# A change to a kernel

A Trainium2 kernel in Tile. Each change is traced through the code before it is run; then its result is given, and at the end why.

## The inputs

From the reference program:

~~~python
D_MODEL = 1024
BATCH = 1
SEQ = 2048
DEPTH = 1
D_MIX = D_MODEL
DN_WIDTH = D_MIX // 2
DN_HEADS = 4
DN_HEAD_DIM = DN_WIDTH // DN_HEADS
CONV_K = 4
DN_CHUNK = 64
SGU_WIDTH = D_MIX - DN_WIDTH
SGU_GROUPS = 4
SGU_GROUP_DIM = SGU_WIDTH // SGU_GROUPS
SGU_CHUNK = 128
IN_COLS = 4 * DN_WIDTH + 2 * DN_HEADS + 2 * SGU_WIDTH
MOE_GROUPS = 8
EXPERTS_PER_GROUP = 8
N_EXPERTS = MOE_GROUPS * EXPERTS_PER_GROUP
TOP_K = 2
D_EXPERT = D_MODEL // 2
MOE_BLOCK = 128
DEEPNORM_ALPHA = (2.0 * DEPTH) ** 0.25
DEEPNORM_BETA = (8.0 * DEPTH) ** -0.25
LN_EPS = 1e-5
RMS_EPS = 1e-6
kernel_name = "hybrid_deltanet_sgu_hmoe_deepnorm"
_first_inputs = setup_inputs
_narrow_inputs = setup_inputs
~~~

The reference program's inputs, by name, type and shape:

~~~text
x: float32 [1, 2048, 1024]
w_in: float32 [1, 1024, 3080]
conv_w: float32 [1, 4, 1536]
a_log: float32 [1, 4]
dt_bias: float32 [1, 4]
dn_norm_w: float32 [1, 128]
sgu_ln_g: float32 [1, 512]
sgu_ln_b: float32 [1, 512]
w_spatial: float32 [1, 4, 128, 128]
b_spatial: float32 [1, 4, 128]
w_out: float32 [1, 1024, 1024]
ln1_g: float32 [1, 1024]
ln1_b: float32 [1, 1024]
w_router_group: float32 [1, 1024, 8]
b_router_group: float32 [1, 8]
w_router_expert: float32 [1, 1024, 64]
b_router_expert: float32 [1, 64]
w_gate: float32 [1, 64, 1024, 512]
w_up: float32 [1, 64, 1024, 512]
w_down: float32 [1, 64, 512, 1024]
ln2_g: float32 [1, 1024]
ln2_b: float32 [1, 1024]
~~~

## The kernel

This version passes the check below. Parts that the changes do not touch are left out, as marked.

~~~python
import math
from contextlib import ExitStack
import numpy as np
import concourse.bass as bass
import concourse.tile as tile
from concourse import mybir
from concourse.masks import make_identity
F32 = mybir.dt.float32
FR = mybir.dt.float32r
BF = mybir.dt.bfloat16
I32 = mybir.dt.int32
U32 = mybir.dt.uint32
AF = mybir.ActivationFunctionType
OP = mybir.AluOpType
AX = mybir.AxisListType
PSUM = bass.MemoryType.PSUM
P = 128
D = 1024
S = 2048
NT = S // P
CH = 512
NCH = S // CH
TPC = CH // P
H = 4
KD = D // P
NE = 64
DE = 512
ALPHA = 2.0 ** 0.25
LN_EPS = 1e-5
RMS_EPS = 1e-6
SENT = 4096
GW = 344
def bc(ap, shape):
    return ap.to_broadcast(shape)
class K:
    def __init__(self, tc, ins, out, scr):
        self.tc, self.nc, self.i, self.out, self.scr = tc, tc.nc, ins, out, scr
    def split(self, hi, lo, src):
        nc = self.nc
        nc.scalar.activation(hi, src, AF.Copy)
        nc.vector.tensor_tensor(lo, src, hi.bitcast(F32), OP.subtract)
    def mm3(self, out, xh, xl, wh, wl, start, stop):
        nc = self.nc
        nc.tensor.matmul(out, xh, wh, start=start, stop=False)
        nc.tensor.matmul(out, xh, wl, start=False, stop=False)
        nc.tensor.matmul(out, xl, wh, start=False, stop=stop)
    def consts(self, pool):
        nc = self.nc
        self.ident = pool.tile([P, P], F32, name="ident")
        make_identity(nc, self.ident)
        self.half = pool.tile([P, 16], F32, name="half")
        nc.vector.memset(self.half, -0.5)
    def rpow(self, out, in_, w):
        self.nc.gpsimd.tensor_tensor(out, in_, self.half[:, :w], OP.pow)
    def phase1(self, ctx):
        tc, nc, I = self.tc, self.nc, self.i
        cp = ctx.enter_context(tc.tile_pool(name="p1c", bufs=1))
        xp = ctx.enter_context(tc.tile_pool(name="p1x", bufs=4))
        wp = ctx.enter_context(tc.tile_pool(name="p1w", bufs=3))
        fp = ctx.enter_context(tc.tile_pool(name="p1f", bufs=4))
        tp = ctx.enter_context(tc.tile_pool(name="p1t", bufs=2))
        sp = ctx.enter_context(tc.tile_pool(name="p1s", bufs=3))
        psb = ctx.enter_context(tc.tile_pool(name="p1pb", bufs=4, space=PSUM))
        psd = ctx.enter_context(tc.tile_pool(name="p1pd", bufs=4, space=PSUM))
        ident = self.ident
        ones = cp.tile([P, P], F32, name="ones")
        nc.vector.memset(ones, 1.0)
        tri = cp.tile([P, P], F32, name="tri")
        nc.gpsimd.affine_select(tri, ones, pattern=[[1, P]], compare_op=OP.is_ge, fill=0.0,
                                base=0, channel_multiplier=-1)
        gts = cp.tile([P, P], F32, name="gts")
# ... lines 72 to 76 left out
        for l in rng[1:]:
            b = 1 << l
            t = cp.tile([P, P], F32, name=f"blk{b}")
# ... lines 80 to 89 left out
        for l in rng:
            b = 1 << l
            t = cp.tile([P, P], F32, name=f"bm{b}")
# ... lines 93 to 98 left out
        bm1T = cp.tile([P, P], F32, name="bm1T")
        nc.vector.tensor_tensor(bm1T, blk[2], ident, OP.subtract)
        nc.vector.tensor_tensor(bm1T, bm1T, bm[1], OP.subtract)
        convw = cp.tile([P, 12, 4], F32, name="convw")
        nc.sync.dma_start(convw, I["conv_w"])
        wsT = cp.tile([P, H, P], F32, name="wsT")
# ... lines 105 to 107 left out
        bsp = cp.tile([P, H, P], F32, name="bsp")
        nc.sync.dma_start(bsp.rearrange("p g t -> p (g t)"), I["b_sp"].partition_broadcast(P))
        lng = cp.tile([P, 512], F32, name="lng")
        nc.sync.dma_start(lng, I["sgu_g"].partition_broadcast(P))
        lnb = cp.tile([P, 512], F32, name="lnb")
        nc.sync.dma_start(lnb, I["sgu_b"].partition_broadcast(P))
        dnw = cp.tile([P, P], F32, name="dnw")
        nc.sync.dma_start(dnw, I["dn_w"].partition_broadcast(P))
        alog = cp.tile([P, H], F32, name="alog")
        nc.sync.dma_start(alog, I["a_log"].partition_broadcast(P))
        dtb = cp.tile([P, H], F32, name="dtb")
        nc.sync.dma_start(dtb, I["dt_b"].partition_broadcast(P))
        nc.scalar.activation(alog, alog, AF.Exp)
        carry = cp.tile([P, 12, 3], F32, name="carry")
        nc.vector.memset(carry, 0.0)
        St = [cp.tile([P, H, P], F32, name=f"S{z}") for z in range(2)]
        nc.vector.memset(St[0], 0.0)
        state = 0
        for c in range(NCH):
            xh, xl = [], []
            for q in range(4):
                r = wp.tile([P, 1032], F32, tag="raw", name="xr")
                rv = r[:, :1024].rearrange("p (k t) -> p k t", k=2)
                nc.sync.dma_start(rv, I["xT"][c, :, 2 * q:2 * q + 2, :])
                a = xp.tile([P, 2, CH], FR, tag="xh", name="xh")
                b = xp.tile([P, 2, CH], FR, tag="xl", name="xl")
                self.split(a, b, rv)
                xh.append(a), xl.append(b)
            def xsl(t, k, sl):
                return t[k // 2][:, k % 2, sl]
            zs = [fp.tile([P, 512], F32, tag="zs", name="zs") for _ in range(TPC)]
            vg = [fp.tile([P, 512], F32, tag="vg", name="vg", bufs=4) for _ in range(TPC)]
            ba = sp.tile([P, TPC, 8], F32, tag="ba", name="ba", bufs=1)
            for g in (2, 1, 0):
                ps = [psb.tile([P, 512], F32, tag="big", name="pz") for _ in range(TPC)]
                for k0, k1 in ((0, 3), (3, 6), (6, 8)):
                    n = k1 - k0
                    r = wp.tile([P, 1032], F32, tag="raw", name="wr")
                    hi = wp.tile([P, 1032], FR, tag="hi", bufs=2, name="whi")
                    lo = wp.tile([P, 1032], FR, tag="lo", bufs=2, name="wlo")
# ... lines 148 to 165 left out
            W = TPC * H
            sh = [P, TPC, H]
            g3 = sp.tile(sh, F32, tag="g3", name="g3", bufs=1)
            ab = sp.tile(sh, F32, tag="gab", name="gab", bufs=1)
            mx = sp.tile(sh, F32, tag="gmx", name="gmx", bufs=1)
            be = sp.tile(sh, F32, tag="be", name="be", bufs=1)
            bsq = sp.tile(sh, F32, tag="bsq", name="bsq", bufs=2)
# ... lines 173 to 183 left out
            pg = psd.tile([P, 512], F32, tag="dn", name="pg")
# ... lines 185 to 188 left out
            eg = sp.tile([P, 3, TPC, H], F32, tag="eg", name="eg", bufs=2)
# ... lines 190 to 192 left out
            for t in range(TPC):
                gm = tp.tile([P, H, P], F32, tag="ta", bufs=5, name="gm")
                nc.vector.tensor_tensor(gm, bc(tri.unsqueeze(1), [P, H, P]), bc(g3[:, t, :].unsqueeze(2), [P, H, P]), OP.mult)
                pd = psd.tile([P, 512], F32, tag="dn", name="pd")
                nc.tensor.matmul(pd, gts, gm.rearrange("p h i -> p (h i)"), start=True, stop=True)
                d = fp.tile([P, H, P], F32, tag="dec", name="dec")
# ... lines 199 to 202 left out
            def mtile(m, fin):
                r = wp.tile([P, 1032], F32, tag="raw", name="wr2")
                hi = wp.tile([P, 1032], FR, tag="hi", bufs=2, name="whi2")
                lo = wp.tile([P, 1032], FR, tag="lo", bufs=2, name="wlo2")
                nc.sync.dma_start(r[:, :1024].rearrange("p (k n) -> p k n", k=KD), I["w_q"][m])
                self.split(hi[:, :1024], lo[:, :1024], r[:, :1024])
                ps = psb.tile([P, 512], F32, tag="big", name="pm")
                for k in range(KD):
                    ws = slice(k * P, (k + 1) * P)
                    self.mm3(ps, hi[:, ws], lo[:, ws], xsl(xh, k, slice(0, CH)), xsl(xl, k, slice(0, CH)),
                             k == 0, k == KD - 1)
                if m >= 12:
                    nc.scalar.activation(fin, ps, AF.Gelu_apprx_tanh)
                    return
                pj = tp.tile([P, CH + 3], F32, tag="pj", name="pj")
                nc.scalar.activation(pj[:, 3:], ps, AF.Copy)
                nc.gpsimd.tensor_copy(pj[:, :3], carry[:, m, :])
                nc.gpsimd.tensor_copy(carry[:, m, :], pj[:, CH:])
                acc = tp.tile([P, CH], F32, tag="acc", name="acc")
                nc.vector.tensor_scalar(acc, pj[:, 0:CH], convw[:, m, 0:1], None, op0=OP.mult)
                for j in range(1, 4):
                    nc.vector.scalar_tensor_tensor(acc, pj[:, j:j + CH], convw[:, m, j:j + 1], acc, OP.mult, OP.add)
                nc.scalar.activation(fin, acc, AF.Silu)
            def toktr(src, t):
                pt = psd.tile([P, H, P], F32, tag="dn", name="ptr")
                for h in range(H):
                    nc.tensor.transpose(pt[:, h, :], src[h][:, t * P:(t + 1) * P], ident)
                return pt
            def sumsq(pt, out4):
                sq = tp.tile([P, H, P], F32, tag="ta", bufs=5, name="sq")
                nc.scalar.activation(sq, pt, AF.Square)
                nc.vector.tensor_reduce(out4, sq, AX.X, OP.add)
            hs = [fp.tile([P, CH], F32, tag="kv", name="kT", bufs=6) for _ in range(H)]
# ... lines 236 to 238 left out
            for t in range(TPC):
                pt = toktr(hs, t)
                rk = sp.tile([P, H], F32, tag="rk", name="rk")
                sumsq(pt, rk)
                nc.vector.tensor_scalar(rk, rk, RMS_EPS, None, op0=OP.add)
                self.rpow(rk, rk, H)
                nc.vector.tensor_tensor(rk, rk, bsq[:, t, :], OP.mult)
                kk = fp.tile([P, H, P], F32, tag="kt", name="kt")
                nc.vector.tensor_tensor(kk, pt, bc(rk.unsqueeze(2), [P, H, P]), OP.mult)
                kt.append(kk)
                p2 = psd.tile([P, H, P], F32, tag="dn", name="p2")
                for h in range(H):
                    nc.tensor.transpose(p2[:, h, :], kk[:, h, :], ident)
                kT = fp.tile([P, H, P], F32, tag="ktT", name="ktT")
                nc.scalar.activation(kT, p2, AF.Copy)
                ktT.append(kT)
            hs = [fp.tile([P, CH], F32, tag="kv", name="vT", bufs=6) for _ in range(H)]
# ... lines 256 to 258 left out
            for t in range(TPC):
                pt = toktr(hs, t)
                v = fp.tile([P, H, P], F32, tag="vb", name="vb")
                nc.vector.tensor_tensor(v, pt, bc(bsq[:, t, :].unsqueeze(2), [P, H, P]), OP.mult)
                vb.append(v)
            qT = [fp.tile([P, CH], F32, tag="qT", name="qT") for _ in range(H)]
            for h in range(H):
                mtile(8 + h, qT[h])
            rq = sp.tile([P, TPC, H], F32, tag="rq", name="rq", bufs=2)
# ... lines 268 to 273 left out
            uT = fp.tile([P, H, CH], F32, tag="uT", name="uT", bufs=1)
            for h in range(H):
                mtile(12 + h, uT[:, h, :])
            for t in range(TPC):
                mv = sp.tile([P, H, 2], F32, tag="mv", name="mv")
                for g in range(H):
                    st = sp.tile([P, 6], F32, tag="st", name="st")
                    nc.vector.bn_stats(st, vg[t][:, g * P:(g + 1) * P])
                    nc.vector.bn_aggr(mv[:, g, :], st)
                rs = sp.tile([P, H], F32, tag="rs", name="rs")
                nc.vector.tensor_scalar(rs, mv[:, :, 1], LN_EPS, None, op0=OP.add)
                self.rpow(rs, rs, H)
                vn = tp.tile([P, H, P], F32, tag="ta", bufs=5, name="vn")
# ... lines 287 to 292 left out
                pm = psd.tile([P, H, P], F32, tag="dn", name="pmx")
                for g in range(H):
                    nc.tensor.matmul(pm[:, g, :], vn[:, g, :], wsT[:, g, :], start=True, stop=True)
                yt = tp.tile([P, H, P], F32, tag="ta", bufs=5, name="yts")
                nc.vector.tensor_tensor(yt, pm, bsp, OP.add)
                nc.vector.tensor_tensor(yt, yt, uT[:, :, t * P:(t + 1) * P], OP.mult)
                nc.sync.dma_start(self.scr["yT"][c, :, 4:8, t * P:(t + 1) * P], yt)
            for t in range(TPC):
                tsl = slice(t * P, (t + 1) * P)
                hb = [P, H, P]
                def mask(m):
                    return bc(m.unsqueeze(1), hb)
                nc.gpsimd.tensor_tensor(zs[t].rearrange("p (h d) -> p h d", h=H),
                                        zs[t].rearrange("p (h d) -> p h d", h=H), mask(dnw), OP.mult)
                pk = psd.tile(hb, F32, tag="dn", name="pk")
                for h in range(H):
                    nc.tensor.matmul(pk[:, h, :], ktT[t][:, h, :], ktT[t][:, h, :], start=True, stop=True)
                G = tp.tile(hb, F32, tag="G", bufs=1, name="G")
                nc.scalar.activation(G, pk, AF.Copy)
                X = tp.tile(hb, F32, tag="X", name="X")
                nc.vector.tensor_tensor(X, G, mask(bm1T), OP.mult)
                nc.vector.tensor_tensor(X, mask(ident), X, OP.subtract)
                Y = tp.tile(hb, F32, tag="Y", name="Y")
# ... lines 316 to 318 left out
                while b < P:
                    B = tp.tile(hb, F32, tag="B", bufs=1, name="B")
                    nc.gpsimd.tensor_tensor(B, G, mask(bm[b]), OP.mult)
                    p1 = psd.tile(hb, F32, tag="dn", name="pq")
                    for h in range(H):
                        nc.tensor.matmul(p1[:, h, :], B[:, h, :], X[:, h, :], start=True, stop=True)
                    Q = tp.tile(hb, F32, tag="Q", bufs=1, name="Q")
                    nc.scalar.activation(Q, p1, AF.Copy)
                    p2 = psd.tile(hb, F32, tag="dn", name="pxq")
                    for h in range(H):
                        nc.tensor.matmul(p2[:, h, :], Y[:, h, :], Q[:, h, :], start=True, stop=True)
                    X2 = tp.tile(hb, F32, tag="X", name="X2")
                    nc.vector.tensor_tensor(X2, X, p2, OP.subtract)
                    X = X2
                    b *= 2
                    if b < P:
                        p3 = psd.tile(hb, F32, tag="dn", name="py")
                        for h in range(H):
                            nc.tensor.transpose(p3[:, h, :], X[:, h, :], ident)
                        Y = tp.tile(hb, F32, tag="Y", name="Y2")
                        nc.scalar.activation(Y, p3, AF.Copy)
                T = tp.tile(hb, F32, tag="T", bufs=1, name="T")
                nc.vector.tensor_tensor(T, X, dec[t], OP.mult)
                pa = psd.tile(hb, F32, tag="dn", name="pa")
                for h in range(H):
                    nc.tensor.matmul(pa[:, h, :], ktT[t][:, h, :], qT[h][:, tsl], start=True, stop=True)
                at = tp.tile(hb, F32, tag="at", bufs=1, name="at")
                nc.vector.tensor_tensor(at, pa, dec[t], OP.mult)
                S0, S1 = St[state], St[1 - state]
                state = 1 - state
                pp = psd.tile(hb, F32, tag="dn", name="pp")
                for h in range(H):
                    nc.tensor.matmul(pp[:, h, :], ktT[t][:, h, :], S0[:, h, :], start=True, stop=True)
                R = tp.tile(hb, F32, tag="R", bufs=1, name="R")
                nc.vector.tensor_tensor(R, pp, bc(eg[:, 0, t, :].unsqueeze(2), hb), OP.mult)
                nc.vector.tensor_tensor(R, vb[t], R, OP.subtract)
                pv = psd.tile(hb, F32, tag="dn", name="pv")
                for h in range(H):
                    nc.tensor.matmul(pv[:, h, :], T[:, h, :], R[:, h, :], start=True, stop=True)
                V = tp.tile(hb, F32, tag="V", bufs=1, name="V")
                nc.scalar.activation(V, pv, AF.Copy)
                k2 = tp.tile(hb, F32, tag="ta", bufs=5, name="k2")
                nc.gpsimd.tensor_tensor(k2, kt[t], bc(eg[:, 1, t, :].unsqueeze(2), hb), OP.mult)
                pS = psd.tile(hb, F32, tag="dn", name="pS")
                for h in range(H):
                    nc.tensor.matmul(pS[:, h, :], k2[:, h, :], V[:, h, :], start=True, stop=True)
                for h in range(H):
                    nc.vector.scalar_tensor_tensor(S1[:, h, :], S0[:, h, :], eg[:, 2, t, h:h + 1], pS[:, h, :],
                                                   OP.mult, OP.add)
                po = psd.tile(hb, F32, tag="dn", name="po")
                for h in range(H):
                    nc.tensor.matmul(po[:, h, :], qT[h][:, tsl], S0[:, h, :], start=True, stop=True)
                o = tp.tile(hb, F32, tag="o", bufs=1, name="o")
                nc.vector.tensor_tensor(o, po, bc(eg[:, 0, t, :].unsqueeze(2), hb), OP.mult)
                p4 = psd.tile(hb, F32, tag="dn", name="p4")
                for h in range(H):
                    nc.tensor.matmul(p4[:, h, :], at[:, h, :], V[:, h, :], start=True, stop=True)
                nc.vector.tensor_tensor(o, o, p4, OP.add)
                nc.vector.tensor_tensor(o, o, bc(rq[:, t, :].unsqueeze(2), hb), OP.mult)
                ro = sp.tile([P, H], F32, tag="ro", name="ro")
# ... lines 379 to 384 left out
                py = psd.tile(hb, F32, tag="dn", name="pyt")
                for h in range(H):
                    nc.tensor.transpose(py[:, h, :], o[:, h, :], ident)
                yt = tp.tile(hb, F32, tag="ta", bufs=5, name="ytd")
                nc.scalar.activation(yt, py, AF.Copy)
                nc.sync.dma_start(self.scr["yT"][c, :, 0:4, tsl], yt)
    def phase2(self, ctx, keep):
        tc, nc, I = self.tc, self.nc, self.i
        cp = ctx.enter_context(tc.tile_pool(name="p2c", bufs=1))
        wp = ctx.enter_context(tc.tile_pool(name="p2w", bufs=3))
        yp = ctx.enter_context(tc.tile_pool(name="p2y", bufs=5))
        tp = ctx.enter_context(tc.tile_pool(name="p2t", bufs=2))
        sp = ctx.enter_context(tc.tile_pool(name="p2s", bufs=2))
        psb = ctx.enter_context(tc.tile_pool(name="p2pb", bufs=4, space=PSUM))
        psd = ctx.enter_context(tc.tile_pool(name="p2pd", bufs=4, space=PSUM))
        ident = self.ident
        tab = self.scr["tab"]
        fill = cp.tile([P, 2048], I32, name="fill")
        nc.gpsimd.memset(fill, SENT)
        tv = tab.rearrange("(p r) c -> p (r c)", p=P)
        for z in range(2):
            nc.sync.dma_start(tv[:, z * 2048:(z + 1) * 2048], fill)
        zero = cp.tile([P, 4 * D], F32, name="zero")
        nc.gpsimd.memset(zero, 0.0)
        for z in range(4):
            nc.sync.dma_start(self.scr["part"][z * 512:(z + 1) * 512, :].rearrange("(p r) c -> p (r c)", p=P), zero)
        g1 = cp.tile([P, D], F32, name="g1")
        nc.sync.dma_start(g1, I["ln1_g"].partition_broadcast(P))
        b1 = cp.tile([P, D], F32, name="b1")
        nc.sync.dma_start(b1, I["ln1_b"].partition_broadcast(P))
        wr = cp.tile([P, KD, 72], F32, name="wr")
        nc.sync.dma_start(wr, I["w_r"])
        br = cp.tile([72, 1], F32, name="br")
        nc.sync.dma_start(br, I["b_r"])
        io64 = cp.tile([P, NE], F32, name="io64")
        nc.gpsimd.iota(io64, pattern=[[1, NE]], base=0, channel_multiplier=0, allow_small_or_imprecise_dtypes=True)
        tok = cp.tile([P, NT], I32, name="tok")
        nc.gpsimd.iota(tok, pattern=[[P, NT]], base=0, channel_multiplier=1)
        tokm = cp.tile([P, NT], F32, name="tokm")
        nc.gpsimd.iota(tokm, pattern=[[P, NT]], base=-SENT, channel_multiplier=1, allow_small_or_imprecise_dtypes=True)
        onesb = cp.tile([P, P], BF, name="onesb")
        nc.vector.memset(onesb, 1.0)
        lts = cp.tile([P, P], BF, name="lts")
        nc.gpsimd.affine_select(lts, onesb, pattern=[[1, P]], compare_op=OP.is_gt, fill=0.0,
                                base=0, channel_multiplier=-1)
        eacc = cp.tile([P, NE], BF, name="eacc")
        nc.vector.memset(eacc, 0.0)
        woh, wol = [], []
        for k in range(KD):
            r = wp.tile([P, D], F32, tag="raw", name="wor")
            nc.sync.dma_start(r, I["w_out"][:, k, :])
            a = cp.tile([P, D], FR, name=f"woh{k}")
            b = cp.tile([P, D], FR, name=f"wol{k}")
            self.split(a, b, r)
            woh.append(a), wol.append(b)
        for c in range(NCH):
            yh, yl = [], []
            for q in range(4):
                r = wp.tile([P, 2, CH], F32, tag="raw", name="yr")
                nc.sync.dma_start(r, self.scr["yT"][c, :, 2 * q:2 * q + 2, :])
                a = yp.tile([P, 2, CH], FR, tag="yh", name="yh")
                b = yp.tile([P, 2, CH], FR, tag="yl", name="yl")
                self.split(a, b, r)
                yh.append(a), yl.append(b)
            hT = tp.tile([P, KD, CH], F32, tag="hT", name="hT", bufs=1)
            for t in range(TPC):
                tt = c * TPC + t
                xr = tp.tile([P, D], F32, tag="xr", name="xr2")
                nc.sync.dma_start(xr, I["x"][tt * P:(tt + 1) * P, :])
                st = sp.tile([P, 2, 6], F32, tag="st", name="st2")
                for z in range(2):
                    zz = slice(z * 512, (z + 1) * 512)
                    ps = psb.tile([P, 512], F32, tag="big", name="pout")
                    for k in range(KD):
                        ks = (slice(None), k % 2, slice(t * P, (t + 1) * P))
                        self.mm3(ps, yh[k // 2][ks], yl[k // 2][ks], woh[k][:, zz], wol[k][:, zz], k == 0, k == KD - 1)
                    nc.vector.scalar_tensor_tensor(xr[:, zz], xr[:, zz], ALPHA, ps, OP.mult, OP.add)
                    nc.vector.bn_stats(st[:, z, :], xr[:, zz])
                mv = sp.tile([P, 2], F32, tag="mv", name="mv2")
                nc.vector.bn_aggr(mv, st)
                rs = sp.tile([P, 1], F32, tag="rs", name="rs2")
                nc.vector.tensor_scalar(rs, mv[:, 1:2], LN_EPS, None, op0=OP.add)
                self.rpow(rs, rs, 1)
                hh = tp.tile([P, D], F32, tag="hh", name="hh")
                nc.vector.tensor_scalar(hh, xr, mv[:, 0:1], rs, op0=OP.subtract, op1=OP.mult)
                nc.gpsimd.tensor_tensor(hh, hh, g1, OP.mult)
                nc.vector.tensor_tensor(hh, hh, b1, OP.add)
                nc.sync.dma_start(self.scr["h"][tt * P:(tt + 1) * P, :], hh)
                for z in range(2):
                    pt = psd.tile([P, 4, P], F32, tag="tr", name="pt")
                    for k in range(4):
                        nc.tensor.transpose(pt[:, k, :], hh[:, (4 * z + k) * P:(4 * z + k + 1) * P], ident)
                    nc.scalar.activation(hT[:, 4 * z:4 * z + 4, t * P:(t + 1) * P], pt, AF.Copy)
            pl = psd.tile([72, CH], F32, tag="tr", name="pl")
            for k in range(KD):
                nc.tensor.matmul(pl, wr[:, k, :], hT[:, k, :], start=k == 0, stop=k == KD - 1)
            lT = tp.tile([72, CH], F32, tag="lT", name="lT", bufs=1)
            nc.scalar.activation(lT, pl, AF.Identity, bias=br)
            pt = psd.tile([P, TPC, 72], F32, tag="tr", name="plt")
            for t in range(TPC):
                nc.tensor.transpose(pt[:, t, :], lT[:, t * P:(t + 1) * P], ident[:72, :72])
            lg = sp.tile([P, TPC, 72], F32, tag="lg", name="lg")
            nc.scalar.activation(lg, pt, AF.Copy)
            self.route(c, lg, sp, psd, io64, tok, tokm, onesb, lts, eacc)
        pc = psd.tile([P, NE], F32, tag="tr", name="pc")
        nc.tensor.matmul(pc, onesb, eacc, start=True, stop=True)
        nc.vector.tensor_scalar(keep["nb"], pc[0:1, :], 127.0, None, op0=OP.add)
        nc.vector.tensor_scalar(keep["nb"], keep["nb"], 7, None, op0=OP.arith_shift_right)
        nc.sync.dma_start(keep["slots"], tab[0:P * NE, :].rearrange("(p e) c -> p e c", e=NE))
    def route(self, c, lg, sp, psd, io64, tok, tokm, onesb, lts, eacc):
        nc = self.nc
        T = TPC
        def s3(n, tag, dt=F32):
            return sp.tile([P, T, n], dt, tag=tag, name=tag)
# ... lines 499 to 508 left out
        nc.scalar.activation(ex, ex, AF.Exp)
        pg = s3(1, "pg")
        nc.vector.tensor_reduce(pg, ex, AX.X, OP.add)
        nc.vector.reciprocal(pg, pg)
        wm = s3(64, "wm")
        for t in range(T):
# ... lines 515 to 527 left out
        r = s3(1, "r")
        nc.vector.tensor_scalar(r, d, 1.0, None, op0=OP.add)
        nc.vector.reciprocal(r, r)
        nc.vector.tensor_tensor(w2[:, :, 0:1], r, pg, OP.mult)
        nc.vector.tensor_tensor(w2[:, :, 1:2], d, w2[:, :, 0:1], OP.mult)
        ee = s3(2, "ee")
        nc.vector.tensor_copy(ee, ei[:, :, 0:2])
        nc.vector.scalar_tensor_tensor(ee, bc(gf, [P, T, 2]), 8.0, ee, OP.mult, OP.add)
        E1, E2, EB = s3(64, "E1"), s3(64, "E2"), s3(64, "EB", BF)
        ib = bc(io64.unsqueeze(1), [P, T, NE])
        nc.vector.tensor_tensor(E1, ib, bc(ee[:, :, 0:1], [P, T, NE]), OP.is_equal)
        nc.vector.tensor_tensor(E2, ib, bc(ee[:, :, 1:2], [P, T, NE]), OP.is_equal)
        nc.vector.tensor_tensor(EB, E1, E2, OP.add)
        pp = psd.tile([P, T, NE], F32, tag="tr", name="pp2")
        for t in range(T):
            nc.tensor.matmul(pp[:, t, :], lts, EB[:, t, :], start=True, stop=False)
            nc.tensor.matmul(pp[:, t, :], onesb, eacc, start=False, stop=True)
            nc.vector.tensor_tensor(eacc, eacc, EB[:, t, :], OP.add)
        po = s3(2, "po")
# ... lines 547 to 556 left out
        rec = sp.tile([P, T, 2, 4], I32, tag="rec", name="rec")
        nc.vector.tensor_copy(rec[:, :, :, 0], bc(tok[:, c * T:(c + 1) * T].unsqueeze(2), [P, T, 2]))
        nc.vector.tensor_copy(rec[:, :, :, 1].bitcast(F32), w2)
        for j in range(2):
            nc.vector.tensor_scalar(rec[:, :, j, 2:4:1], cf if j == 0 else cf[:, :, ::-1], float(SENT), None, op0=OP.add)
        for t in range(T):
            for j in range(2):
                nc.gpsimd.indirect_dma_start(
                    out=self.scr["tab"], out_offset=bass.IndirectOffsetOnAxis(ap=row[:, t, j:j + 1].bitcast(U32), axis=0),
                    in_=rec[:, t, j, :], in_offset=None)
    def phase3(self, ctx, keep):
        tc, nc, I = self.tc, self.nc, self.i
        cp = ctx.enter_context(tc.tile_pool(name="p3c", bufs=1))
        rp = ctx.enter_context(tc.tile_pool(name="p3r", bufs=24))
        wp = ctx.enter_context(tc.tile_pool(name="p3w", bufs=3))
        tp = ctx.enter_context(tc.tile_pool(name="p3t", bufs=2))
        sp = ctx.enter_context(tc.tile_pool(name="p3s", bufs=4))
        ps_g = ctx.enter_context(tc.tile_pool(name="p3pg", bufs=4, space=PSUM))
        ps_d = ctx.enter_context(tc.tile_pool(name="p3pd", bufs=2, space=PSUM))
        ps_t = ctx.enter_context(tc.tile_pool(name="p3pt", bufs=2, space=PSUM))
        ident = self.ident
        slots, nb = keep["slots"], keep["nb"]
        g2 = cp.tile([P, D], F32, name="g2")
        nc.sync.dma_start(g2, I["ln2_g"].partition_broadcast(P))
        b2 = cp.tile([P, D], F32, name="b2")
        nc.sync.dma_start(b2, I["ln2_b"].partition_broadcast(P))
        XG = [cp.tile([P, D], F32, name=f"XG{z}") for z in range(2)]
        for z in range(2):
            nc.gpsimd.memset(XG[z], 0.0)
        rowb = cp.tile([P, 1], I32, name="rowb")
        nc.gpsimd.iota(rowb, pattern=[[0, 1]], base=0, channel_multiplier=NE)
        rowi = cp.tile([P, 1], I32, name="rowi")
        def ioff(ap):
            return bass.IndirectOffsetOnAxis(ap=ap.bitcast(U32), axis=0)
        def load(e):
            ws = []
            for k in range(12):
                r = rp.tile([P, D], F32, tag="raw", name="er")
                nc.sync.dma_start(r, I["w_e"][e, :, k, :])
                ws.append(r)
            return ws
        def gather(xg, idx, split):
            nc.gpsimd.indirect_dma_start(out=xg, out_offset=None, in_=self.scr["h"], in_offset=ioff(idx),
                                         bounds_check=S - 1, oob_is_err=False)
            a = tp.tile([P, KD, P], FR if split else F32, tag="xh", name="exh")
            b = tp.tile([P, KD, P], FR, tag="xl", name="exl") if split else None
            for z in range(2):
                pt = ps_t.tile([P, 4, P], F32, tag="tr", name="ept")
                for k in range(4):
                    nc.tensor.transpose(pt[:, k, :], xg[:, (4 * z + k) * P:(4 * z + k + 1) * P], ident)
                zs = slice(4 * z, 4 * z + 4)
                if split:
                    self.split(a[:, zs, :], b[:, zs, :], pt)
                else:
                    nc.scalar.activation(a[:, zs, :], pt, AF.Copy)
            return a, b
        def hidden(pg, pu):
            sg = tp.tile([P, DE], F32, tag="sg", name="sg")
            nc.scalar.activation(sg, pg, AF.Silu)
            nc.vector.tensor_tensor(sg, sg, pu, OP.mult)
            pt = ps_t.tile([P, 4, P], F32, tag="tr", name="hpt")
            for k in range(4):
                nc.tensor.transpose(pt[:, k, :], sg[:, k * P:(k + 1) * P], ident)
            hT = tp.tile([P, 4, P], F32, tag="hT", name="hT3")
            nc.scalar.activation(hT, pt, AF.Copy)
            return hT
        def down(hT, ws, idx, xg):
            w = idx[:, 1:2].bitcast(F32)
            f = tp.tile([P, D], F32, tag="f", name="f")
            nc.scalar.activation(f, xg, AF.Copy, scale=ALPHA)
            nc.gpsimd.indirect_dma_start(out=f, out_offset=None, in_=self.scr["part"], in_offset=ioff(idx[:, 3:4]),
                                         bounds_check=S - 1, oob_is_err=False)
            st = sp.tile([P, 2, 6], F32, tag="st", name="st3")
            for z in range(2):
                zz = slice(z * 512, (z + 1) * 512)
                pd = ps_d.tile([P, 512], F32, tag="dn", name="epd")
                for k in range(4):
                    nc.tensor.matmul(pd, hT[:, k, :], ws[8 + k][:, zz], start=k == 0, stop=k == 3)
                nc.vector.scalar_tensor_tensor(f[:, zz], pd, w, f[:, zz], OP.mult, OP.add)
                nc.vector.bn_stats(st[:, z, :], f[:, zz])
            nc.gpsimd.indirect_dma_start(out=self.scr["part"], out_offset=ioff(idx[:, 2:3]), in_=f, in_offset=None,
                                         bounds_check=S - 1, oob_is_err=False)
            mv = sp.tile([P, 2], F32, tag="mv", name="mv3")
            nc.vector.bn_aggr(mv, st)
            rs = sp.tile([P, 2], F32, tag="rs", name="rs3")
            nc.vector.tensor_scalar(rs[:, 0:1], mv[:, 1:2], LN_EPS, None, op0=OP.add)
            self.rpow(rs[:, 0:1], rs[:, 0:1], 1)
            nc.vector.scalar_tensor_tensor(rs[:, 1:2], mv[:, 0:1], -1.0, rs[:, 0:1], OP.mult, OP.mult)
            o = tp.tile([P, D], F32, tag="o", name="o3")
            nc.scalar.activation(o, f, AF.Identity, bias=rs[:, 1:2], scale=rs[:, 0:1])
            nc.vector.tensor_tensor(o, o, g2, OP.mult)
            nc.gpsimd.tensor_tensor(o, o, b2, OP.add)
            nc.gpsimd.indirect_dma_start(out=self.out, out_offset=ioff(idx[:, 3:4]), in_=o, in_offset=None,
                                         bounds_check=S - 1, oob_is_err=False)
        reg = nc.alloc_registers("blocks")
        ws = load(0)
        x0 = gather(XG[0], slots[:, 0, 0:1], True)
        for e in range(NE):
            idx = slots[:, e, :]
            xh, xl = x0
            nxt = load(e + 1) if e + 1 < NE else None
            pg = ps_g.tile([P, DE], F32, tag="gu", name="pg3")
            pu = ps_g.tile([P, DE], F32, tag="gu", name="pu3")
            for k in range(KD):
                hi = wp.tile([P, D], FR, tag="hi", name="ehi")
                lo = wp.tile([P, D], FR, tag="lo", name="elo")
                self.split(hi, lo, ws[k])
                self.mm3(pg, xh[:, k, :], xl[:, k, :], hi[:, :DE], lo[:, :DE], k == 0, k == KD - 1)
                self.mm3(pu, xh[:, k, :], xl[:, k, :], hi[:, DE:], lo[:, DE:], k == 0, k == KD - 1)
            hT = hidden(pg, pu)
            if e + 1 < NE:
                x0 = gather(XG[(e + 1) % 2], slots[:, e + 1, 0:1], True)
            down(hT, ws, idx, XG[e % 2])
            nc.regs_load(reg, nb[0:1, e:e + 1])
            n = nc.snap(reg, min_val=0, max_val=NT)
            with tc.If(n > 1):
                nc.vector.tensor_scalar(rowi, rowb, float(P * NE + e), None, op0=OP.add)
                with tc.For_i(1, n, 1):
                    ix = sp.tile([P, 4], I32, tag="ix", name="ix", bufs=1)
                    nc.gpsimd.indirect_dma_start(out=ix, out_offset=None, in_=self.scr["tab"], in_offset=ioff(rowi))
                    nc.vector.tensor_scalar(rowi, rowi, float(P * NE), None, op0=OP.add)
                    xg = XG[e % 2]
                    xT, _ = gather(xg, ix[:, 0:1], False)
                    pg = ps_g.tile([P, DE], F32, tag="gu", name="pg4")
                    pu = ps_g.tile([P, DE], F32, tag="gu", name="pu4")
                    for k in range(KD):
                        nc.tensor.matmul(pg, xT[:, k, :], ws[k][:, :DE], start=k == 0, stop=k == KD - 1)
                        nc.tensor.matmul(pu, xT[:, k, :], ws[k][:, DE:], start=k == 0, stop=k == KD - 1)
                    down(hidden(pg, pu), ws, ix, xg)
            ws = nxt
    def run(self):
        tc = self.tc
        with ExitStack() as ctx:
            cp = ctx.enter_context(tc.tile_pool(name="base", bufs=1))
            self.consts(cp)
            keep = {"nb": cp.tile([1, NE], I32, name="nb"), "slots": cp.tile([P, NE, 4], I32, name="slots")}
            with ExitStack() as c1:
                self.phase1(c1)
            with ExitStack() as c2:
                self.phase2(c2, keep)
            with ExitStack() as c3:
                self.phase3(c3, keep)
def nc_half_pos(k, pool):
    if not hasattr(k, "halfp"):
        k.halfp = pool.tile([P, 16], F32, name="halfp")
        k.nc.vector.memset(k.halfp, 0.5)
    return k.halfp
def layout(inputs):
    a = {k: np.asarray(v) for k, v in inputs.items()}
    o = {}
    x = a["x"][0]
    o["x"] = x
    o["xT"] = x.T.reshape(KD, P, NCH, CH).transpose(2, 1, 0, 3)
    w = a["w_in"][0]
    order = np.r_[512:1024, 1024:1536, 0:512, 2056:2568]
    o["w_q"] = w[:, order].reshape(KD, P, 16, P).transpose(2, 1, 0, 3)
    order = np.r_[1536:2048, 2568:3080, 2048:2056]
    o["w_t"] = w[:, order].reshape(KD, P, 3, GW).transpose(2, 1, 0, 3)
    order = np.r_[512:1024, 1024:1536, 0:512]
    o["conv_w"] = a["conv_w"][0][:, order].reshape(4, 12, P).transpose(2, 1, 0)
    o["w_sp"] = a["w_spatial"][0].transpose(2, 0, 1)
    o["b_sp"] = a["b_spatial"][0].reshape(512)
# ... lines 719 to 723 left out
    o["w_r"] = np.concatenate([a["w_router_group"][0], a["w_router_expert"][0]], 1).reshape(KD, P, 72).transpose(1, 0, 2)
    o["b_r"] = np.concatenate([a["b_router_group"][0], a["b_router_expert"][0]])[:, None]
    gu = np.concatenate([a["w_gate"][0], a["w_up"][0]], 2).reshape(NE, KD, P, D)
    dn = a["w_down"][0].reshape(NE, DE // P, P, D)
    o["w_e"] = np.concatenate([gu, dn], 1).transpose(0, 2, 1, 3)
    return {k: np.ascontiguousarray(v) for k, v in o.items()}
_IN_ORDER = ["x", "xT", "w_q", "w_t", "conv_w", "w_sp", "b_sp", "sgu_g", "sgu_b", "dn_w", "a_log", "dt_b", "w_out",
             "ln1_g", "ln1_b", "ln2_g", "ln2_b", "w_r", "b_r", "w_e"]
def kernel(**inputs):
    import concourse.bacc as _bacc
    from concourse.bass_utils import run_bass_kernel_spmd as _run
    arrays = layout(inputs)
    nc = _bacc.Bacc("TRN2", target_bir_lowering=False, num_devices=1)
    ins = {k: nc.dram_tensor("in_" + k, v.shape, F32, kind="ExternalInput").ap() for k, v in arrays.items()}
    out = nc.dram_tensor("out_0", (S, D), F32, kind="ExternalOutput").ap()
    with tile.TileContext(nc) as tc:
        scr = {"yT": tc.dram_tile([NCH, P, KD, CH], F32, name="scr_yT"),
               "h": tc.dram_tile([S, D], F32, name="scr_h"),
               "part": tc.dram_tile([S, D], F32, name="scr_part"),
               "tab": tc.dram_tile([S * NE, 4], I32, name="scr_tab")}
        K(tc, ins, out, scr).run()
    r = _run(nc, [{"in_" + k: v for k, v in arrays.items()}], core_ids=[0])
    return r.results[0]["out_0"].reshape(1, S, D)
~~~

## The check

Each version is built for the chip and then run in the instruction-level simulator with its race detector on. The run must end, and the outputs must be finite and agree with the reference within bounds. A version can fail by a data race, a semaphore race, a deadlock, NaN or inf, wrong values, a read of memory that it has not written, or a refusal by the build. The simulator fills memory that was never written with NaN and refuses most reads of bytes that still belong to an earlier tile. Tile gives a tile its slot at its first write; tiles of one tag take their slots in the order in which the code first writes them, while other ready work may be reordered; a deadlock over slots is found when the kernel is built. The race detector takes semaphore waits and drains, with what follows from them, as order. Queue order serves between TensorE's matmuls and transposes, except in the row-tile case below; on another engine it does not order a compute instruction's write after an earlier compute instruction's read, whatever the distance. It also counts as data races, when nothing orders them, two engines on one PSUM bank and 32-partition quadrant, reads included; two matmuls from different row tiles of one tiling mode into one bank and quadrant; and two Pool instructions in which different Q7 cores both read or both write the same 16 partitions, the cores being counted from each operand's start partition. A wait on an engine's compute instruction covers its earlier compute instructions. Most reads of SBUF or PSUM bytes last written under another tensor's name are refused, padding included.

## Change 1, to the kernel above

~~~diff
--- before.py
+++ after.py
@@ -406,8 +406,9 @@
             nc.sync.dma_start(tv[:, z * 2048:(z + 1) * 2048], fill)
         zero = cp.tile([P, 4 * D], F32, name="zero")
         nc.gpsimd.memset(zero, 0.0)
-        for z in range(4):
-            nc.sync.dma_start(self.scr["part"][z * 512:(z + 1) * 512, :].rearrange("(p r) c -> p (r c)", p=P), zero)
+        for g in range(8):
+            for z in range(4):
+                nc.sync.dma_start(self.scr["part"][g][z * 512:(z + 1) * 512, :].rearrange("(p r) c -> p (r c)", p=P), zero)
         g1 = cp.tile([P, D], F32, name="g1")
         nc.sync.dma_start(g1, I["ln1_g"].partition_broadcast(P))
         b1 = cp.tile([P, D], F32, name="b1")
@@ -567,7 +568,7 @@
     def phase3(self, ctx, keep):
         tc, nc, I = self.tc, self.nc, self.i
         cp = ctx.enter_context(tc.tile_pool(name="p3c", bufs=1))
-        rp = ctx.enter_context(tc.tile_pool(name="p3r", bufs=24))
+        rp = ctx.enter_context(tc.tile_pool(name="p3r", bufs=26))
         wp = ctx.enter_context(tc.tile_pool(name="p3w", bufs=3))
         tp = ctx.enter_context(tc.tile_pool(name="p3t", bufs=2))
         sp = ctx.enter_context(tc.tile_pool(name="p3s", bufs=4))
@@ -576,16 +577,19 @@
         ps_t = ctx.enter_context(tc.tile_pool(name="p3pt", bufs=2, space=PSUM))
         ident = self.ident
         slots, nb = keep["slots"], keep["nb"]
+        NX = 3
         g2 = cp.tile([P, D], F32, name="g2")
         nc.sync.dma_start(g2, I["ln2_g"].partition_broadcast(P))
         b2 = cp.tile([P, D], F32, name="b2")
         nc.sync.dma_start(b2, I["ln2_b"].partition_broadcast(P))
-        XG = [cp.tile([P, D], F32, name=f"XG{z}") for z in range(2)]
-        for z in range(2):
+        XG = [cp.tile([P, D], F32, name=f"XG{z}") for z in range(NX)]
+        for z in range(NX):
             nc.gpsimd.memset(XG[z], 0.0)
         rowb = cp.tile([P, 1], I32, name="rowb")
         nc.gpsimd.iota(rowb, pattern=[[0, 1]], base=0, channel_multiplier=NE)
         rowi = cp.tile([P, 1], I32, name="rowi")
+        reg = nc.alloc_registers("blocks")
+        order = [g * 8 + j for j in range(8) for g in range(8)]
         def ioff(ap):
             return bass.IndirectOffsetOnAxis(ap=ap.bitcast(U32), axis=0)
         def load(e):
@@ -595,9 +599,16 @@
                 nc.sync.dma_start(r, I["w_e"][e, :, k, :])
                 ws.append(r)
             return ws
-        def gather(xg, idx, split):
-            nc.gpsimd.indirect_dma_start(out=xg, out_offset=None, in_=self.scr["h"], in_offset=ioff(idx),
+        def gather(xg, idx):
+            nc.gpsimd.indirect_dma_start(out=xg, out_offset=None, in_=self.scr["h"], in_offset=ioff(idx[:, 0:1]),
                                          bounds_check=S - 1, oob_is_err=False)
+        def start_f(e, xg, idx):
+            f = tp.tile([P, D], F32, tag="f", name="f", bufs=3)
+            nc.scalar.activation(f, xg, AF.Copy, scale=ALPHA)
+            nc.gpsimd.indirect_dma_start(out=f, out_offset=None, in_=self.scr["part"][e // 8], in_offset=ioff(idx[:, 3:4]),
+                                         bounds_check=S - 1, oob_is_err=False)
+            return f
+        def transp(xg, split):
             a = tp.tile([P, KD, P], FR if split else F32, tag="xh", name="exh")
             b = tp.tile([P, KD, P], FR, tag="xl", name="exl") if split else None
             for z in range(2):
@@ -610,31 +621,32 @@
                 else:
                     nc.scalar.activation(a[:, zs, :], pt, AF.Copy)
             return a, b
-        def hidden(pg, pu):
+        def hidden_a(pg, pu):
             sg = tp.tile([P, DE], F32, tag="sg", name="sg")
             nc.scalar.activation(sg, pg, AF.Silu)
             nc.vector.tensor_tensor(sg, sg, pu, OP.mult)
+            return sg
+        def hidden_b(sg):
             pt = ps_t.tile([P, 4, P], F32, tag="tr", name="hpt")
             for k in range(4):
                 nc.tensor.transpose(pt[:, k, :], sg[:, k * P:(k + 1) * P], ident)
             hT = tp.tile([P, 4, P], F32, tag="hT", name="hT3")
             nc.scalar.activation(hT, pt, AF.Copy)
             return hT
-        def down(hT, ws, idx, xg):
+        def down(hT, ws, pool=ps_d, tag="dn"):
+            pd = [pool.tile([P, 512], F32, tag=tag, name="epd") for _ in range(2)]
+            for k in range(4):
+                for z in range(2):
+                    nc.tensor.matmul(pd[z], hT[:, k, :], ws[8 + k][:, z * 512:(z + 1) * 512], start=k == 0, stop=k == 3)
+            return pd
+        def finish(e, pd, f, idx):
             w = idx[:, 1:2].bitcast(F32)
-            f = tp.tile([P, D], F32, tag="f", name="f")
-            nc.scalar.activation(f, xg, AF.Copy, scale=ALPHA)
-            nc.gpsimd.indirect_dma_start(out=f, out_offset=None, in_=self.scr["part"], in_offset=ioff(idx[:, 3:4]),
-                                         bounds_check=S - 1, oob_is_err=False)
             st = sp.tile([P, 2, 6], F32, tag="st", name="st3")
             for z in range(2):
                 zz = slice(z * 512, (z + 1) * 512)
-                pd = ps_d.tile([P, 512], F32, tag="dn", name="epd")
-                for k in range(4):
-                    nc.tensor.matmul(pd, hT[:, k, :], ws[8 + k][:, zz], start=k == 0, stop=k == 3)
-                nc.vector.scalar_tensor_tensor(f[:, zz], pd, w, f[:, zz], OP.mult, OP.add)
+                nc.vector.scalar_tensor_tensor(f[:, zz], pd[z], w, f[:, zz], OP.mult, OP.add)
                 nc.vector.bn_stats(st[:, z, :], f[:, zz])
-            nc.gpsimd.indirect_dma_start(out=self.scr["part"], out_offset=ioff(idx[:, 2:3]), in_=f, in_offset=None,
+            nc.gpsimd.indirect_dma_start(out=self.scr["part"][e // 8], out_offset=ioff(idx[:, 2:3]), in_=f, in_offset=None,
                                          bounds_check=S - 1, oob_is_err=False)
             mv = sp.tile([P, 2], F32, tag="mv", name="mv3")
             nc.vector.bn_aggr(mv, st)
@@ -648,13 +660,24 @@
             nc.gpsimd.tensor_tensor(o, o, b2, OP.add)
             nc.gpsimd.indirect_dma_start(out=self.out, out_offset=ioff(idx[:, 3:4]), in_=o, in_offset=None,
                                          bounds_check=S - 1, oob_is_err=False)
-        reg = nc.alloc_registers("blocks")
-        ws = load(0)
-        x0 = gather(XG[0], slots[:, 0, 0:1], True)
-        for e in range(NE):
-            idx = slots[:, e, :]
+        def sl(i):
+            return slots[:, order[i], :]
+        wss = {0: load(order[0])}
+        fs = {}
+        for i in range(2):
+            gather(XG[i], sl(i))
+        fs[0] = start_f(order[0], XG[0], sl(0))
+        x0 = transp(XG[0], True)
+        pend = None
+        for i in range(NE):
+            e = order[i]
+            ws = wss.pop(i)
             xh, xl = x0
-            nxt = load(e + 1) if e + 1 < NE else None
+            if i + 1 < NE:
+                wss[i + 1] = load(order[i + 1])
+                fs[i + 1] = start_f(order[i + 1], XG[(i + 1) % NX], sl(i + 1))
+            if i + 2 < NE:
+                gather(XG[(i + 2) % NX], sl(i + 2))
             pg = ps_g.tile([P, DE], F32, tag="gu", name="pg3")
             pu = ps_g.tile([P, DE], F32, tag="gu", name="pu3")
             for k in range(KD):
@@ -663,10 +686,13 @@
                 self.split(hi, lo, ws[k])
                 self.mm3(pg, xh[:, k, :], xl[:, k, :], hi[:, :DE], lo[:, :DE], k == 0, k == KD - 1)
                 self.mm3(pu, xh[:, k, :], xl[:, k, :], hi[:, DE:], lo[:, DE:], k == 0, k == KD - 1)
-            hT = hidden(pg, pu)
-            if e + 1 < NE:
-                x0 = gather(XG[(e + 1) % 2], slots[:, e + 1, 0:1], True)
-            down(hT, ws, idx, XG[e % 2])
+                if k == 2 and pend is not None:
+                    finish(*pend)
+            sg = hidden_a(pg, pu)
+            if i + 1 < NE:
+                x0 = transp(XG[(i + 1) % NX], True)
+            pd = down(hidden_b(sg), ws)
+            pend = (e, pd, fs.pop(i), sl(i))
             nc.regs_load(reg, nb[0:1, e:e + 1])
             n = nc.snap(reg, min_val=0, max_val=NT)
             with tc.If(n > 1):
@@ -675,15 +701,17 @@
                     ix = sp.tile([P, 4], I32, tag="ix", name="ix", bufs=1)
                     nc.gpsimd.indirect_dma_start(out=ix, out_offset=None, in_=self.scr["tab"], in_offset=ioff(rowi))
                     nc.vector.tensor_scalar(rowi, rowi, float(P * NE), None, op0=OP.add)
-                    xg = XG[e % 2]
-                    xT, _ = gather(xg, ix[:, 0:1], False)
+                    xg = XG[i % NX]
+                    gather(xg, ix)
+                    f = start_f(e, xg, ix)
+                    xT, _ = transp(xg, False)
                     pg = ps_g.tile([P, DE], F32, tag="gu", name="pg4")
                     pu = ps_g.tile([P, DE], F32, tag="gu", name="pu4")
                     for k in range(KD):
                         nc.tensor.matmul(pg, xT[:, k, :], ws[k][:, :DE], start=k == 0, stop=k == KD - 1)
                         nc.tensor.matmul(pu, xT[:, k, :], ws[k][:, DE:], start=k == 0, stop=k == KD - 1)
-                    down(hidden(pg, pu), ws, ix, xg)
-            ws = nxt
+                    finish(e, down(hidden_b(hidden_a(pg, pu)), ws, ps_g, "gu"), f, ix)
+        finish(*pend)
     def run(self):
         tc = self.tc
         with ExitStack() as ctx:
@@ -739,7 +767,7 @@
     with tile.TileContext(nc) as tc:
         scr = {"yT": tc.dram_tile([NCH, P, KD, CH], F32, name="scr_yT"),
                "h": tc.dram_tile([S, D], F32, name="scr_h"),
-               "part": tc.dram_tile([S, D], F32, name="scr_part"),
+               "part": [tc.dram_tile([S, D], F32, name=f"scr_part{g}") for g in range(8)],
                "tab": tc.dram_tile([S * NE, 4], I32, name="scr_tab")}
         K(tc, ins, out, scr).run()
     r = _run(nc, [{"in_" + k: v for k, v in arrays.items()}], core_ids=[0])
~~~

### Trace

1. Hunks in the diff's order.
- phase2: zeroing loops over `scr["part"][g]`, g = 0..7, from the same `zero` tile.
- phase3 pools: `p3r` goes from 24 to 26 slots.
- `NX = 3`: three `XG` tiles. `reg` moves up and `order` is new.
- `gather` is cut into `gather`, `start_f` (tag "f", now 3 slots) and `transp`.
- `hidden` is cut into `hidden_a` and `hidden_b`. `down` now only runs matmuls into two PSUM tiles. `finish` does the combine, both scatters and the norm.
- Main loop: index i, expert `e = order[i]`. Gathers run two ahead, `f` one ahead, and `finish` is deferred to k == 2 of the next trip.
- Overflow loop: `xg = XG[i % NX]`, with `down` in tag "gu".
- A last `finish(*pend)`.
- `kernel`: eight DRAM tiles `scr_part0..7`.

2. Zeroing. Each `[g][z * 512:(z + 1) * 512, :]` is 512 rows by 1024, which makes 4 rows or 4096 elements per partition. `zero` is `[P, 4 * D]`, so the shapes match. All 2048 rows of each of the eight tensors are written, under the names later read. The name `g` collides with nothing read later in the printed part of phase2.

3. Expert order. `[g * 8 + j for j in range(8) for g in range(8)]` gives 0, 8, 16, ..., 56, 1, 9, ..., 63, each expert once. Can a token's second expert now run before its first? `ee = gf * 8 + ei` uses one `gf` for both choices, so with `ei` an index inside the group both lie in one group. The lines that make `ei` and `cf` are left out. Inside group g, j still ascends, so whichever expert came first in ascending order still does. `part[e // 8]` is then the same tensor for both.

4. Does `start_f` read a partial before it is written? Trip 7 runs `start_f(order[8] = 1)`, which reads `part[0]`. Expert 0 is i = 0, and its deferred finish is issued in trip 1 at k == 2. Its overflow blocks were issued in trip 0. In general, position i + 1 is read in trip i, and the previous expert of that group is i - 7, finished in trip i - 6. For i = 62, position 63 is expert 63 in group 7; expert 62 is position 55, finished in trip 56. The write always precedes the read in program order, and both name the same tensor, so the dependency is tracked. With a single `part`, or with ascending e, a read one ahead would come before the deferred write; the interleave leaves distance 8.

5. Overflow blocks run before block 0 of the same expert is finished. Does this break a sum? A token appears once in one expert, so the block rows are different tokens. `start_f(e, xg, ix)` needs only partials from a lower j, which are complete in program order. Nothing in these overflow blocks depends on block 0's finish.

6. `XG` rotation. Before the loop: gather 0 to XG[0], gather 1 to XG[1], `start_f` and `transp` on XG[0].
Trip 0: `start_f(1)` reads XG[1], gather 2 fills XG[2], `transp` reads XG[1], and overflow overwrites XG[0], whose copy and transposes were already issued.
Trip 1: `start_f(2)` reads XG[2], gather 3 fills XG[0], `transp` reads XG[2], overflow uses XG[1].
Trip 62: `start_f(63)` reads XG[0], and no gather is issued.
Trip 63 has none of these, and overflow uses XG[0]. The overflow buffer i % 3 is never i + 1 or i + 2 mod 3. Rows skipped for an out-of-range index keep memset zeros or older finite rows, and the `memset` covers all three tiles.

7. Slots of tag "f". At `start_f(i + 1)` in trip i the live ones are fs[i - 1] (pending), fs[i] and the new one: three. By the overflow loop, finish(i - 1) has been issued at k == 2, so fs[i], fs[i + 1] and the loop's own `f` make three. Does the fourth request ever come before a release in code? Trip 1 asks for fs[2] with fs[0] and fs[1] live and trip 0's loop copy over. Three slots suffice, with none spare.

8. PSUM. Pools are 4 + 2 + 2 = 8 banks. "dn": `pd` of trip i holds both slots until finish in trip i + 1 at k == 2; the next `down` is issued after that trip's `hidden_b`. Inside the overflow loop both "dn" slots are occupied, so `down` there takes `ps_g, "gu"`: pg4, pu4 and two epd make four. pg3 and pu3 were last read in `hidden_a`, before the branch, so all four are free on entry. The epd tiles are `[P, 512]` F32, one bank each. "tr" is used for short spans of at most two.

9. Accumulation in `down`. The order k outer, z inner interleaves two groups, each with `start` at k == 0. The Trainium skill, on PSUM, says that a first matmul clears the bits of its whole bank in the written quadrants, so two open groups in one bank would spoil each other. Here `pd[0]` and `pd[1]` are separate tiles in separate banks. The values stay intact.

10. Other tags. "xh"/"xl": x0 for i + 1 holds one slot over the branch and the loop's xT takes the other, as xh of trip i ended with its mm3 calls. "raw": 12 tiles of ws[i] plus 12 of ws[i + 1] are 24 of 26. ws[i] is last read in trip i's overflow loop, before load(i + 2). "hT", "sg", "o" and the small tags hold no tile across a trip.

11. Space per partition: raw 26 × 4096 = 106496; hi and lo 24576; tp is 16384 + 4096 + 4096 + 12288 + 8192 = 45056; three XG, g2 and b2 20480; base and small tiles about 2.5 KB. The total is near 199 KB in decimal against about 213 KB usable. It fits.

12. The deferred finish as a schedule. It sits between mm3 calls of open groups pg and pu, yet issues only DVE, ACT, Pool and DMA work on other banks. DVE reads `pd`, complete on TensorE since the previous trip. Could it form a cycle with Pool? The `part` gather of fs[i + 1] precedes it and waits only on work issued earlier. Program order is a feasible schedule for every tag, so no cycle arises.

13. Operands. `pd[z]` is the only PSUM tensor input of its `scalar_tensor_tensor`; `w` is a `[P, 1]` SBUF scalar, as before. Pool ops touch only SBUF. `ioff(idx[:, 0:1])` on `slots[:, e, :]` has the form `idx[:, 3:4]` already had. `down`'s default `pool=ps_d` binds after `ps_d` exists. `regs_load` still uses `nb[0:1, e:e + 1]` with the real expert number, and rowi uses the same e, so counts and table rows agree.

14. Ends. Trip 63 finishes position 62 at k == 2, and the last `finish(*pend)` handles position 63, so every block is scattered to `out`. `fs.pop(i)` and `wss.pop(i)` each find their key.

15. Weighing. No step leaves a fault. The riskiest new access is the early read of `part[e // 8]` in `start_f`, closed by the `order` line together with one tensor per group. The tight resource is tag "f", closed by `bufs=3` against three live tiles. The remaining doubt lies in the unprinted `cf` and `ei` lines and in scheduling tiles across the branch. The forecast is a pass.

Verdict before the run: it passes the check (chance of passing: 88 in 100).

### Result

The version passed the check.

## Why change 1 passed

A near version deadlocked:

~~~text
DeadlockException: Deadlock detected!
Tile epd_11381 (needed by I-11315, BassTileLoopBlock from kernel.py::701) is waiting for a slot of tag 'dn' of pool 'p3pd' (bufs=2); all of that tag's slots are held by epd_11271, epd_11272.
If the tiles on a line above must be live at the same time, raise bufs= for their tag or give some of them another tag.
  line 768, in kernel: with tile.TileContext(nc) as tc:
~~~

From that version to this one:

~~~diff
--- before.py
+++ after.py
@@ -634,6 +634,6 @@
             nc.scalar.activation(hT, pt, AF.Copy)
             return hT
-        def down(hT, ws):
-            pd = [ps_d.tile([P, 512], F32, tag="dn", name="epd") for _ in range(2)]
+        def down(hT, ws, pool=ps_d, tag="dn"):
+            pd = [pool.tile([P, 512], F32, tag=tag, name="epd") for _ in range(2)]
             for k in range(4):
                 for z in range(2):
@@ -697,5 +697,4 @@
             n = nc.snap(reg, min_val=0, max_val=NT)
             with tc.If(n > 1):
-                finish(*pend)
                 nc.vector.tensor_scalar(rowi, rowb, float(P * NE + e), None, op0=OP.add)
                 with tc.For_i(1, n, 1):
@@ -712,5 +711,5 @@
                         nc.tensor.matmul(pg, xT[:, k, :], ws[k][:, :DE], start=k == 0, stop=k == KD - 1)
                         nc.tensor.matmul(pu, xT[:, k, :], ws[k][:, DE:], start=k == 0, stop=k == KD - 1)
-                    finish(e, down(hidden_b(hidden_a(pg, pu)), ws), f, ix)
+                    finish(e, down(hidden_b(hidden_a(pg, pu)), ws, ps_g, "gu"), f, ix)
         finish(*pend)
     def run(self):
~~~

The tightest point is the overflow loop. On entry, `pend = (e, pd, fs.pop(i), sl(i))` still owns both `pd` tiles, and their last reader is the deferred `finish(*pend)`, placed at `k == 2` of the next trip or after the last trip. `p3pd` has 2 slots, so nothing is left in "dn".

The passing call `down(hidden_b(hidden_a(pg, pu)), ws, ps_g, "gu")` avoids it. Before the branch `hidden_a` has last read pg3 and pu3, so the four "gu" slots serve pg4, pu4 and two epd tiles.

In the near version the loop's `down` used "dn". The message says epd_11381, needed by a `BassTileLoopBlock`, waits while epd_11271 and epd_11272 hold both slots. These are likely the pending pair; the message does not name their trip. Its extra `finish(*pend)` inside `tc.If` did not free them, likely because the same tiles are read again by the later, unconditional `finish`. The deciding rule is from the message: all slots of the tag are held. That build gave no program.

The early partial read stays right because `order` sets consecutive experts of one group eight positions apart, so `finish` of the earlier one is issued before `start_f` of the later.

On a chip. No chip run of this version is shown, and a pass in the simulator leaves that open.

The trace in hindsight. The forecast was right. Step 8 decided it: both "dn" slots are held over the branch, and the loop takes exactly four "gu" banks.
Step 4 is false where it says that "With a single `part`" the read "would come before the deferred write". With the new `order`, position i + 1 is still read in trip i and its group's previous position i - 7 is finished in trip i - 6, whatever the number of tensors; only ascending e puts that read first. Step 15 repeats this in part: the `order` line alone closes that read, without one tensor per group.
Step 1 is false where it says that `gather` is cut into `gather`, `start_f` and `transp`: the lines of `start_f` come from the old `down`, and the old `gather` gave only the new `gather` and `transp`.
Step 3 rested on the left-out lines that make `ei` and `cf`. The pass settles, for the checked inputs, its doubt about them and the doubt in step 15 about scheduling tiles across the branch.

To carry over. When a consumer is deferred to the next trip, count the slots its tiles hold through every loop block in between, and give that block's tiles of the same kind a tag with enough slots free there, or raise `bufs=`. An extra consumer inside the branch does not help while a later one still reads the tiles.
